# A change to a kernel

A Trainium2 kernel in raw Bass. Each change is traced through the code before it is run; then its result is given, and at the end why.

## The inputs

From the reference program:

~~~python
D_MODEL = 1024
BATCH = 1
SEQ = 512
DEPTH = 2
GRID_W = 64
CTX_LEN = 256
N_EVEN = (DEPTH + 1) // 2
N_ODD = DEPTH // 2
EPS = 1e-6
ML_HEADS = 4
ML_DK = 64
ML_DV = 128
ML_CHUNK = 64
SC_WIDTH = D_MODEL // 2
CONV_K = 3
HYB_SIZES = (ML_HEADS * ML_DK, ML_HEADS * ML_DK, ML_HEADS * ML_DV, ML_HEADS * ML_DV, 4 * ML_HEADS, SC_WIDTH, SC_WIDTH, SC_WIDTH)
HYB_IN = sum(HYB_SIZES)
HYB_OUT = ML_HEADS * ML_DV + SC_WIDTH
ATT_HEADS = 16
KV_HEADS = 4
HEAD_DIM = 64
ATT_IN = (ATT_HEADS + 2 * KV_HEADS) * HEAD_DIM
Q_BLOCK = 128
ROPE_THETA = 10000.0
MLP_HIDDEN = 4 * D_MODEL
DEPTH_2 = 1
CHUNK = 64
N_MEM = 256
SB_HEADS = 8
SB_HEAD_DIM = 64
SB_WIDTH = SB_HEADS * SB_HEAD_DIM
SB_BLOCK = 128
CONV_CH = 256
CONV_WIDTH = 31
SSM_CH = 256
SSM_GROUP = 16
SSM_GROUPS = SSM_CH // SSM_GROUP
SSM_STATE = 64
MIX_WIDTH = SB_WIDTH + CONV_CH + SSM_CH
IN_PROJ = 3 * SB_WIDTH + 2 * CONV_CH + SSM_CH
XA_HEADS = 4
XA_HEAD_DIM = D_MODEL // XA_HEADS
XA_WIDTH = XA_HEADS * XA_HEAD_DIM
def setup_inputs(seed=0):
    out = dict(first_inputs(seed))
    for name, value in second_inputs(seed + 1).items():
        if name != "x":
            out[name + "_2"] = value
    return out
def setup_inputs(seed=0):
    import zlib
    import numpy as np
    out = dict(_drawn_inputs(seed))
    spreads = {}
    factors = {'mlstm_norm_g': 6.261,
     'q_norm_g': 8.0,
     'k_norm_g': 8.0,
     'norm_mix_g_2': 6.666,
     'sb_q_norm_g_2': 8.0,
     'sb_k_norm_g_2': 8.0,
     'conv_dw_b_2': 7.826,
     'conv_ln_g_2': 8.0,
     'conv_ln_b_2': 8.0,
     'ssm_lam_re_2': 8.0,
     'ssm_lam_im_2': 3.111,
     'ssm_log_dt_2': 4.075,
     'ssm_b_re_2': 4.426,
     'ssm_b_im_2': 4.128,
     'ssm_c_re_2': 4.698,
     'ssm_c_im_2': 4.089,
     'branch_norm_g_2': 7.237,
     'norm_xa_g_2': 8.0,
     'norm_mem_g_2': 8.0,
     'xa_q_norm_g_2': 8.0,
     'xa_k_norm_g_2': 8.0,
     'norm_ffn_g_2': 8.0}
    for name, (base, spread) in spreads.items():
        noise = np.random.default_rng([zlib.crc32(name.encode()), seed]).standard_normal(out[name].shape)
        drawn = base * np.exp(spread * noise) if base else spread * noise
        out[name] = __import__('jax').numpy.asarray(drawn.astype(out[name].dtype))
    for name, factor in factors.items():
        out[name] = (out[name] * factor).astype(out[name].dtype)
    return out
~~~

## The kernel

This version passes the check below. Parts that the changes do not touch are left out, as marked.

~~~python
from contextlib import ExitStack
import numpy as np
import concourse.bass as bass
from concourse import mybir
F32 = mybir.dt.float32
F32R = mybir.dt.float32r
ALU = mybir.AluOpType
ACT = mybir.ActivationFunctionType
AX = mybir.AxisListType
P = 128
D = 1024
KC = D // P
NCTX = 256
NX = 512
NT = NCTX + NX
# ... lines 16 to 21 left out
ATT_HEADS, KV_HEADS, HEAD_DIM = 16, 4, 64
SB_HEADS = 8
CONV_W = 31
FFN_GROUPS = (8, 8, 6)
RING = 4
AHEAD = 3
RAW_RING = 2
TILE = KC * P
# ... lines 30 to 34 left out
ADA_PE = 12
ADA_ROWS = 4
C_ONE, C_ID, C_BLK, C_MF, C_MB, C_TRI, C_NEG, C_MS = range(8)
# ... lines 38 to 46 left out
PC = column_numbers([("ada_b", 96), ("n1g", 16), ("n2g", 16), ("conv_w", 12), ("mn_g", 4), ("gate_b", 4),
           ("qg", 1), ("kg", 1), ("mixg", 8), ("sbqg", 1), ("sbkg", 1), ("dww", 62), ("dwb", 2),
# ... lines 49 to 56 stand in the diff
    p += [("q0", "A")] * 2 + [("k0", "A")] * 2 + [("gate0", "V")] + [("v0", "W")] * 4
# ... lines 58 to 69 left out
def first(kind, nth=0):
    at = [i for i, (k, _) in enumerate(PLAN) if k == kind]
    return at[nth]
T_OUT1 = first("out1")
# ... lines 74 to 81 stand in the diff
        def S(name):
            if name not in sems:
                sems[name] = stack.enter_context(nc.semaphore(name))
            return sems[name]
        base = nc.sbuf_base + (-nc.sbuf_base) % 64
        at = [base]
        def sb(name, shape, dt=F32, offset=None):
            size = 4 * int(np.prod(shape[1:]))
            if offset is None:
                offset = at[0]
                at[0] += size + (-size) % 32
            assert offset + size <= nc.sbuf_usable_end, (name, offset, size)
            return nc.alloc_sbuf_tensor_at(name, shape, dt, offset=offset)
        X = sb("X", [P, KC, NT])
        ha_at = at[0]
# ... lines 97 to 101 left out
        ada_at = at[0]
# ... lines 103 to 114 left out
        ZERO = sb("ZERO", [P, 2])
        EPSC = sb("EPSC", [P, 2])
        arena = at[0]
# ... lines 118 to 135 left out
        PS = nc.alloc_psum_tensor("PS", [P, 8, 512], F32)
        def const(i, rows=P, cols=P):
            return CST[0:rows, i, 0:cols]
        def pc(col, n=1, rows=P):
            return PCT[0:rows, col:col + n]
        def H(k):
            return (HA if k < 4 else HB)[:, k % 4]
        def bank(slot, r):
            return PS[:, 2 * slot, 0:NCTX] if r == "c" else PS[:, 2 * slot + 1, 0:NX]
# ... lines 145 to 150 left out
        def of_norm(n, step, value):
            order = ["0a", "0b", "1a", "1b", "2a", "2b", "2c"]
            if step in ("sq", "acc"):
                order.insert(3, "2m")
            elif step in ("scaled", "hi", "lo"):
                order.insert(4, "2m")
            def count(x):
                if step == "acc" and x not in ("0a", "2m"):
                    return KC - 1
                return {"sum": 2, "rsqrt": 2, "root": 1}.get(step, KC)
            return sum(count(x) for x in order[:order.index(n)]) + value
# ... lines 162 to 220 left out
        KHL = sb("KHL", [P, KV_HEADS, NT], F32R, offset=arena + 32768)
        KH = sb("KH", [P, 2, NT], F32R, offset=arena + 63488)
        KL = sb("KL", [P, 2, NT], F32R, offset=cb_at)
# ... lines 224 to 228 left out
        HT = sb("HT", [P, NX], offset=arena + 69632)
# ... lines 230 to 256 left out
        HJOBS = [(1 + c, r, KA[:, c, REG[r][0]:REG[r][1]], PC["kg"], r == "x") for c in range(2) for r in "xc"]
# ... lines 258 to 262 left out
        ROPE_BANK, ROPE_SUM = [4, 6], 2
# ... lines 264 to 266 left out
        SMALL = sb("SMALL", [P, 1536], offset=ada_at)
        PRM = sb("PRM", [P, 24, KC], offset=prm_at)
# ... lines 269 to 273 left out
        UU = sb("UU", [P, 2, NX], offset=arena + 40960)
        CY = sb("CY", [P, 2, NX], offset=arena + 45056)
# ... lines 276 to 279 left out
        GR = sb("GR", [P, 2, NX], offset=arena + 67584)
        CH = sb("CH", [P, 2, NX + 32], offset=arena + 49152)
        YS = sb("YS", [P, 2, NX], offset=arena + 45056)
# ... lines 283 to 286 left out
        SPB = sb("SPB", [P, 1280], offset=arena + 63744)
# ... lines 288 to 300 stand in the diff
        HR3 = sb("HR3", [P, 2, NX], offset=arena + 36864)
        HT3 = sb("HT3", [P, 2, NX], offset=arena + 40960)
        XP = sb("XP", [P, 2, NCTX], offset=arena + 45056)
# ... lines 304 to 310 stand in the diff
# ... lines 311 to 316 left out
        GATE_BANK, VALUE_BANK = [7, 2], [0, 6]
# ... lines 318 to 326 left out
        jobs2 += [(10 + 2 * h, [(KM[:, 2 * h + i, :], PC["xkg"] + i) for i in range(2)], NCTX, C_ONE, 256) for h in range(4)]
        HEADS2 = Head("hm", jobs2, SQ2, HR2, HT2)
        HEADS3 = Head("hq", [(1 + 2 * h, [(XQ[:, 2 * h + i, :], PC["xqg"] + i) for i in range(2)], NX, C_ONE, 256)
                             for h in range(4)], SQ3, HR3, HT3)
# ... lines 331 to 336 stand in the diff
# ... lines 337 to 353 left out
        def _(sp):
            def load(dst, src, name):
                sp.dma_start(dst, src).then_inc(S(name), 16)
# ... lines 357 to 390 left out
            def stretch(t, end):
                if (end - t) // 16 > 0:
                    with sp.Fori(0, (end - t) // 16) as q:
                        for j in range(16):
                            weights(t + j, q)
                    t += (end - t) // 16 * 16
                for j in range(t, end):
                    weights(j)
            stretch(t, T_OUT1 + 1)
            def move(dst, src, name):
                sp.dma_start(dst.bitcast(F32), src.bitcast(F32)).then_inc(S(name), 16)
            for kv in range(KV_HEADS):
# ... lines 403 to 417 stand in the diff
                if n >= 3:
                    sp.wait_ge(S("att_scores"), 6 * (n - 2))
                move(QB[0:64, n % 3, :], QH[p, c, :], f"q_in{n % 3}")
# ... lines 421 to 437 stand in the diff
            sp.wait_ge(S("out_done"), 16 * KC)
        @block.gpsimd
        def _(pool):
            def low(t, q=0):
                pool.wait_ge(S("w_hi"), q * 4 + t + 1)
                for half in (slice(0, TILE // 2), slice(TILE // 2, TILE)):
                    a = pool.tensor_tensor(HL[:, t % RING, 1, half], RAW[:, t % RAW_RING, half],
                                           HL[:, t % RING, 0, half].bitcast(F32), ALU.subtract)
                a.then_inc(S("w_lo"), 1)
            def lows(t, end):
                if (end - t) // 4 > 0:
                    with pool.Fori(0, (end - t) // 4) as q:
                        for j in range(4):
                            low(t + j, q)
                    t += (end - t) // 4 * 4
                for j in range(t, end):
                    low(j)
            lows(0, 25 + AHEAD)
            pool.wait_ge(S("act_once"), ACT_ONCE["cols_read"])
            pool.wait_ge(S("tile_done"), 25)
# ... lines 458 to 484 left out
            def link(ins):
                linked[0] += 1
                ins.then_inc(S("pool_link"), 1)
                pool.wait_ge(S("pool_link"), linked[0])
            def tt(out, a, b, op):
                return pool.tensor_tensor(out, a, b, op)
            def turn_products(wide):
# ... lines 492 to 496 left out
                tt(TS_[:, :, wide:2 * wide], s0, wc, ALU.mult)
                link(tt(PX[:, 1, :, 0:wide], c0, ws, ALU.mult))
            def turn_sums(wide):
# ... lines 500 to 523 stand in the diff
# ... lines 524 to 564 left out
                mm.then_inc(S("tile_done"), 1)
# ... lines 566 to 581 left out
                            mm.then_inc(S("tile_done"), 1)
# ... lines 583 to 594 left out
                    mm.then_inc(S("tile_done"), 1)
# ... lines 596 to 624 left out
                    mm.then_inc(S("tile_done"), 1)
# ... lines 626 to 834 left out
            for i in range(1, SLOTS + 1):
# ... lines 836 to 838 left out
                for j, job in enumerate(HJOBS):
                    if job[0] == i - 1:
                        head_sum(j)
# ... lines 842 to 848 stand in the diff
# ... lines 849 to 866 left out
            def att_scores(n, kb):
                g, kv = 6 * n + kb, kv_of(n)
# ... lines 869 to 875 left out
            def att_values(g):
                n, kb = g // 6, g % 6
                kv = kv_of(n)
# ... lines 879 to 947 left out
            for i in range(SLOTS2):
# ... lines 949 to 958 left out
                for j, job in enumerate(HEADS2.jobs[:-1]):
                    if job[0] == i - 1:
# ... lines 961 to 993 stand in the diff
                if h == 0:
                    pe.wait_ge(S("hm_scaled"), 8)
                    pe.wait_ge(S("free_V"), freed_by["V"][T_OUT2])
                    pe.wait_ge(S("free_A"), freed_by["A"][T_OUT2])
                for i in (3, 2, 1, 0):
                    if h:
# ... lines 1000 to 1009 stand in the diff
                    values(h - 1)
                for i in (3, 2, 1, 0):
                    pe.wait_ge(S("sb_softplus"), 4 * h + 4 - i)
                    for j in range(i, 4):
                        mm = pe.matmul(PS[:, i, j * P:NX], const(C_TRI if j == i else C_NEG),
# ... lines 1015 to 1022 stand in the diff
                    pe.wait_ge(S("sb_out"), h // 2)
                for i in (3, 2, 1, 0):
                    pe.wait_ge(S("sb_weights"), 4 * h + 4 - i)
                    mm = pe.matmul(PS[p, 6, i * P:NX], VS[:, i, h * 64:h * 64 + 64],
                                   AB[:, h % 2, SB_OFF[i]:SB_OFF[i] + NX - i * P], start=(i == 3), stop=(i == 0),
# ... lines 1028 to 1035 stand in the diff
                g = MIX_GROUP[k]
# ... lines 1037 to 1047 stand in the diff
                                   start=(c == 0), stop=(c == 1))
                mm.then_inc(S("glu_done"), 1)
            pe.wait_ge(S("y_read"), 2)
# ... lines 1051 to 1131 left out
        def _(act):
# ... lines 1133 to 1137 left out
                    act.wait_ge(S("tile_done"), q * per["T"] + t - RING + 1)
# ... lines 1139 to 1141 left out
                act.wait_ge(S("tile_done"), q * per["T"] + t + 1)
            def evac(t, regions, dst, func=ACT.Copy, scale=1.0, sem="free_A"):
# ... lines 1144 to 1147 left out
            def square(n, k, lo, hi, sem, value):
                act.wait_ge(S(sem), value)
                if k >= 2:
                    act.wait_ge(S("norm_acc"), of_norm(n, "acc", k - 1))
                act.activation(SQ[:, k % 2, lo:hi], X[:, k, lo:hi], ACT.Square).then_inc(S("norm_sq"), 1)
# ... lines 1153 to 1254 left out
                            act.wait_ge(S("tile_done"), t)
# ... lines 1256 to 1328 left out
            act.wait_ge(S("tile_done"), 25)
# ... lines 1330 to 1374 left out
            def values_high():
                act.wait_ge(S("free_V"), freed_by["V"][T_OUT1 - 10])
# ... lines 1377 to 1381 left out
                act.activation(VH[:, :, :, 0:64], VA[:, :, :].rearrange("p b (k d) -> p b k d", d=64),
                               ACT.Copy).then_inc(S("act_once"), 1)
            def fixed_keys(k):
# ... lines 1385 to 1391 stand in the diff
                act.wait_ge(S("hn_ready"), j + 1)
                act.activation(HSPLIT[j][0], HJOBS[j][2], ACT.Copy).then_inc(S("hn_high"), 1)
# ... lines 1394 to 1406 left out
                    act.sem_inc(S("free_A"), 1)
# ... lines 1408 to 1420 left out
            def att_exp(g):
# ... lines 1422 to 1427 left out
                act.activation(high, full, ACT.Copy).then_inc(S("att_ph"), 1)
            def att_high(c):
                act.wait_ge(S("att_out"), 2 * c + 2)
                act.activation(H(c)[:, 0, NCTX:NT], RC[:, :], ACT.Copy).then_inc(S("att_high"), 1)
            for g in range(6 * ATT_HEADS):
# ... lines 1433 to 1436 left out
                if g % 6 == 4 and n >= 2 and n % 2 == 0:
# ... lines 1438 to 1444 stand in the diff
# ... lines 1445 to 1460 left out
                act.sem_inc(S("free_A"), 1)
            def heads_rsqrt(hd, j):
# ... lines 1463 to 1467 left out
                act.wait_ge(S(hd.name + "_rsqrt"), (3 if hd is HEADS2 else 2) * j + 1)
# ... lines 1469 to 1474 left out
# ... lines 1475 to 1481 stand in the diff
                act.activation(HT2[:, i, :], bank(t % 2, "x"), ACT.Exp, scale=-1.0).then_inc(S("free_A"), 1)
# ... lines 1483 to 1499 left out
                            act.wait_ge(S("tile_done"), t)
# ... lines 1501 to 1533 left out
            for h in range(SB_HEADS):
# ... lines 1535 to 1548 left out
                if h == 0:
                    for k in range(AHEAD):
                        high(t + k)
                for i in (3, 2, 1, 0):
# ... lines 1553 to 1558 stand in the diff
                if 2 <= k < 6:
                    act.wait_ge(S("sb_out"), k - 1)
                if k >= 6:
                    act.wait_ge(S("glu_out"), k - 5)
                if k >= 2:
                    act.wait_ge(S("mix_sum"), k - 1)
                act.activation(SQM[:, k % 2, :], mix_source(k), ACT.Square).then_inc(S("mix_square"), 1)
            def mix_root(g):
                act.wait_ge(S("mix_sum"), (2, 6, 8)[g])
# ... lines 1568 to 1669 left out
        def _(dve):
            linked = [0]
            def link(ins):
                linked[0] += 1
                ins.then_inc(S("dve_link"), 1)
                dve.wait_ge(S("dve_link"), linked[0])
# ... lines 1676 to 1753 left out
                    dve.wait_ge(S("tile_done"), t + m + 1)
# ... lines 1755 to 1763 left out
                    def low(j):
                        dve.wait_ge(S("hid_v"), q * 8 + 32 * layer + j + 1)
                        dve.wait_ge(S("hid_hi"), q * 8 + 32 * layer + j + 1)
                        dve.tensor_tensor(HID[:, j, 1, lo:hi], T2[:, j % 2, lo:hi],
                                          HID[:, j, 0, lo:hi].bitcast(F32), ALU.subtract).then_inc(S("hid_ready"), 1)
# ... lines 1769 to 1785 left out
                        dve.wait_ge(S("tile_done"), q * 16 + t0 + 8 + m + 1)
# ... lines 1787 to 1836 left out
                    dve.wait_ge(S("tile_done"), tiles)
# ... lines 1838 to 1846 left out
            def tt(out, a, b, op):
                return dve.tensor_tensor(out, a, b, op)
# ... lines 1849 to 1911 left out
            dve.wait_ge(S("tile_done"), 5)
# ... lines 1913 to 1961 left out
                dve.wait_ge(S("tile_done"), t + 2)
# ... lines 1963 to 2014 left out
            def state(n):
                d, b = ML_STEPS[n]
                if WITH_STATE[n]:
                    dve.wait_ge(S("state_sums"), states_until(n + 1))
                    for c in range(2):
                        for i in range(2):
                            p, o = slice(64 * i, 64 * i + 64), slice(i * (ML_DV + 1), (i + 1) * (ML_DV + 1))
                            a = dve.scalar_tensor_tensor(STATE[d][p, c, o], STATE[d][p, c, o], RHO[p, d, c, b:b + 1],
                                                         PS[p, STATE_BANK[c], o], ALU.mult, ALU.add)
                    a.then_inc(S("state_new"), 1)
# ... lines 2025 to 2056 left out
            dve.wait_ge(S("tile_done"), 25)
# ... lines 2058 to 2092 left out
            dve.wait_ge(S("tile_done"), t + 2)
# ... lines 2094 to 2219 left out
            dve.wait_ge(S("norm_hi"), of_norm("2a", "hi", KC))
            link(dve.memset(CH[:, :, 0:CONV_W - 1], 0.0))
            for i in range(2):
                dve.wait_ge(S("free_A"), freed_by["A"][t + 2 * i + 3])
                link(dve.tensor_scalar(HT2[:, i, :], HT2[:, i, :], 1.0, None, ALU.add))
                link(dve.reciprocal(HT2[:, i, :], HT2[:, i, :]))
                dve.wait_ge(S("tile_done"), t + 2 * i + 4)
                dve.tensor_tensor(CH[:, i, CONV_W - 1:CONV_W - 1 + NX], bank((t + 2 * i + 3) % 2, "x"), HT2[:, i, :],
                                  ALU.mult).then_inc(S("free_V"), 1)
            dve.wait_ge(S("free_V"), freed_by["V"][t + 6])
# ... lines 2230 to 2249 stand in the diff
                        w = pc(PC["dww"] + c * CONV_W + k)
                        src = CH[:, c, k:k + NX]
                        so_far = PS[:, TAP_BANK[c], :]
                        into = CY[:, c, :] if k == CONV_W - 1 else so_far
# ... lines 2254 to 2279 left out
            dve.wait_ge(S("cv_sum"), 1)
# ... lines 2281 to 2287 stand in the diff
            dve.sem_inc(S("cv_var_read"), 1)
            for c in range(2):
# ... lines 2290 to 2296 stand in the diff
            dve.tensor_tensor(CY[:, :, :], CY[:, :, :], CH[:, :, 0:NX], ALU.mult).then_inc(S("cv_act"), 1)
# ... lines 2298 to 2355 stand in the diff
                if h:
                    dve.wait_ge(S("sb_args"), 4 * h)
                for i in (3, 2, 1, 0):
                    dve.wait_ge(S("sb_ln"), 2 * h + 2)
                    o = slice(SB_OFF[i], SB_OFF[i] + NX - i * P)
                    dve.scalar_tensor_tensor(SPB[:, o], PS[:, i, i * P:NX], 0.0, AB[:, h % 2, o], ALU.max,
                                             ALU.add).then_inc(S("sb_softplus"), 1)
# ... lines 2363 to 2372 stand in the diff
# ... lines 2373 to 2383 left out
            def mix_low(k):
                m = MIX_ORDER[k]
                dve.wait_ge(S("mix_hi"), k + 1)
                dve.tensor_tensor(H(m)[:, 1, NCTX:NT], TB[:, k % 4, :], H(m)[:, 0, NCTX:NT].bitcast(F32),
                                  ALU.subtract).then_inc(S("mix_lo"), 1)
            def gate(c):
                dve.wait_ge(S("glu_exp"), 3 * c + 3)
# ... lines 2391 to 2398 stand in the diff
# ... lines 2399 to 2477 left out
                def low(j):
                    dve.wait_ge(S("hid_hi"), q * 8 + 64 + before + j + 1)
                    dve.tensor_tensor(HID[:, j, 1, x], VB[:, j % 2, x], HID[:, j, 0, x].bitcast(F32),
                                      ALU.subtract).then_inc(S("hid_ready"), 1)
# ... lines 2482 to 2490 left out
                    dve.wait_ge(S("tile_done"), q * per["T"] + t + 2 * j + 2)
# ... lines 2492 to 2501 left out
                    dve.wait_ge(S("tile_done"), q * per["T"] + t + 2 * n + m + 1)
# ... lines 2503 to 2520 left out
    rows = TILE // width * P
# ... lines 2522 to 2585 left out
def constants():
# ... lines 2587 to 2596 left out
# ... lines 2597 to 2609 stand in the diff
def rope_tables():
    half = HEAD_DIM // 2
    inv = np.float32(10000.0) ** (-np.arange(0, half, 2, dtype=np.float32) / np.float32(half))
# ... lines 2613 to 2618 left out
def kernel(**inputs):
    import concourse.bacc as bacc
    from concourse.bass_utils import run_bass_kernel_spmd
    x = {k: np.asarray(v) for k, v in inputs.items()}
    nc = bacc.Bacc("TRN2", target_bir_lowering=False, num_devices=1)
# ... lines 2624 to 2630 stand in the diff
        "x_in": features(np.concatenate([x["ctx"][0], x["x"][0]], axis=0)),
        "mem": features(x["mem_2"][0]),
        "c_vec": np.ascontiguousarray(vec),
# ... lines 2634 to 2641 stand in the diff
# ... lines 2642 to 2648 left out
~~~

## The check

Each version is built for the chip and then run in the instruction-level simulator with its race detector on. The run must end, and the outputs must be finite and agree with the reference within bounds. A version can fail by a data race, a semaphore race, a deadlock, NaN or inf, wrong values, a read of memory that it has not written, or a refusal by the build. The simulator fills memory that was never written with NaN and refuses most reads of bytes that still belong to an earlier tile. The race detector takes semaphore waits and drains, with what follows from them, as order. Queue order serves between TensorE's matmuls and transposes, except in the row-tile case below; on another engine it does not order a compute instruction's write after an earlier compute instruction's read, whatever the distance. It also counts as data races, when nothing orders them, two engines on one PSUM bank and 32-partition quadrant, reads included; two matmuls from different row tiles of one tiling mode into one bank and quadrant; and two Pool instructions in which different Q7 cores both read or both write the same 16 partitions, the cores being counted from each operand's start partition. A wait on an engine's compute instruction covers its earlier compute instructions. Most reads of SBUF or PSUM bytes last written under another tensor's name are refused, padding included.

## Change 1, to the kernel above

~~~diff
--- before.py
+++ after.py
@@ -49,8 +49,8 @@
            ("lng", 2), ("lnb", 2), ("brg", 8), ("xag", 8), ("memg", 8), ("xqg", 2), ("xkg", 2),
            ("ffng", 8), ("qs8", 1), ("lamr", 8), ("lami", 8), ("ldt", 8), ("ssd", 2)])
 ONCE = {n: i + 1 for i, n in enumerate(("eps_set", "prm_ready", "c_silu", "first_gains", "v_ones", "v_split"))}
-ACT_ONCE = {n: i + 1 for i, n in enumerate(("ada_row0", "ada_row1", "ada_row2", "rho_rows", "k_tok", "cols_read", "row_exp", "mask_set", "sel_set", "v_high", "att_fixed"))}
-PE_ONCE = {n: i + 1 for i, n in enumerate(("k_turn", "row_cols"))}
+ACT_ONCE = {n: i + 1 for i, n in enumerate(("ada_row0", "ada_row1", "ada_row2", "rho_rows", "k_tok", "cols_read", "row_exp", "mask_set", "sel_set", "v_high", "att_fixed", "lag_out"))}
+PE_ONCE = {n: i + 1 for i, n in enumerate(("k_turn", "row_cols", "lag_sums"))}
 PLAN = []
 def _plan():
     p = []
@@ -74,8 +74,11 @@
 T_U2 = first("u2")
 T_OUT2 = first("out2")
 T_TURNS = T_U2 - 24
+MOVED = {"keys": 16 * 5 * KV_HEADS, "u4": 16 * (5 * KV_HEADS + 16), "lags": 16 * (5 * KV_HEADS + 32),
+         "y": [16 * (5 * KV_HEADS + 48), 16 * (5 * KV_HEADS + 64)]}
+T_POWERS = T_U2 - 5
 LAST_TILE = len(PLAN)
-def block_program(nc, wstream, adastream, xin, mem, cvec, pcols, consts, ropes, ssm_b, ssm_c, small, out):
+def block_program(nc, wstream, adastream, xin, mem, cvec, pcols, consts, ropes, ssm, small, out):
     stack = ExitStack()
     with stack:
         sems = {}
@@ -288,13 +291,17 @@
         TC = sb("TC", [P, KC, P], offset=cb_at)
         TS_ = sb("TS_", [P, KC, P], offset=cb_at + 4096)
         BT = sb("BT", [P, 2, KC, P], offset=ha_at + 8192)
-        CC = sb("CC", [P, 2, KC, P], offset=ha_at + 16384)
-        BX = sb("BX", [P, 2, 4, P], offset=arena + 68864)
+        CP = sb("CP", [P, 2, KC, P], offset=ha_at + 16384)
+        SSM = sb("SSM", [P, 4, KC, 32], offset=arena + 68864)
+        PW = sb("PW", [P, 2, KC, 32], offset=ada_at + 6144)
+        KER = sb("KER", [P, 2, P], offset=ada_at + 6144)
+        LAG = sb("LAG", [P, KC, P], offset=ha_at + 32768)
+        U4 = sb("U4", [P, KC, P], offset=ha_at + 45056)
         PX = sb("PX", [P, 2, KC, 64], offset=arena + 67840)
         DTM = sb("DTM", [P, 2, NX], offset=ha_at + 24576)
-        IN = sb("IN", [P, 2, 2, NX], offset=ha_at + 28672)
-        ZZ = sb("ZZ", [P, 2, NX], offset=ha_at + 38912)
-        XX = sb("XX", [P, 2, NX], offset=ha_at + 43008)
+        IN = sb("IN", [P, 2, NX], offset=ha_at + 28672)
+        ZZ = sb("ZZ", [P, 2, NX], offset=ha_at + 36864)
+        XX = sb("XX", [P, 2, NX], offset=ha_at + 40960)
         RSG = sb("RSG", [P, 3, NX], offset=arena + 61440)
         XQ = sb("XQ", [P, KC, NX], offset=arena + 16384)
         SQ3 = sb("SQ3", [P, 2, NX], offset=arena + 32768)
@@ -304,7 +311,7 @@
         XT = sb("XT", [P, 2, 2, NX], offset=arena + 49152)
         VB = sb("VB", [P, 2, NT], offset=arena + 61440)
         (R_DT, R_MAG, R_TH, R_COS, R_SIN, R_FR, R_FI, R_W0C, R_W7N, R_W7C, R_W7S, R_T0, R_T1, R_T2, R_T3, R_AR,
-         R_AI) = range(17)
+         R_AI, R_LR, R_M4) = range(19)
         def prm(i, c=None):
             return PRM[:, i, :] if c is None else PRM[:, i, c:c + 1]
         MIX_ORDER = [4, 5, 0, 1, 2, 3, 6, 7]
@@ -331,6 +338,7 @@
         SM2 = sb("SM2", [P, 4, 16], offset=prm_at)
         SB_OFF = [0, 512, 896, 1152]
         SLOTS2 = 19
+        STATE_IN, LAGS, STATE_OUT, STATE_Y = [0, 1], 2, [4, 6], 6
         ML_STEPS = [(0, 0), (1, 1), (0, 1), (1, 0), (0, 2), (1, 5), (0, 3), (1, 4), (0, 4), (1, 3), (0, 5), (1, 2)]
         N_ML = len(ML_STEPS)
         SECOND = [any(b == ML_STEPS[i][1] for i in range(n)) for n, (_, b) in enumerate(ML_STEPS)]
@@ -403,15 +411,15 @@
                 if kv % 2 == 0:
                     sp.wait_ge(S("hn_low"), kv + 2)
                 p, c = slice(64 * (kv % 2), 64 * (kv % 2) + 64), kv // 2
-                move(KHL[0:64, kv, :], KH[p, c, :], "k_in")
-                move(KHL[64:P, kv, :], KL[p, c, :], "k_in")
+                move(KHL[0:64, kv, :], KH[p, c, :], "moved")
+                move(KHL[64:P, kv, :], KL[p, c, :], "moved")
                 for i in range(3):
                     s = 3 * kv + i
-                    move(H(s // 2)[0:64, s % 2, 0:256], KH[p, c, 256 * i:256 * i + 256], "k_in")
+                    move(H(s // 2)[0:64, s % 2, 0:256], KH[p, c, 256 * i:256 * i + 256], "moved")
                 if kv == 1:
                     stretch(T_OUT1 + 1, T_OUT1 + 3)
             stretch(T_OUT1 + 3, T_OUT1 + RING + 1)
-            sp.wait_ge(S("k_in"), 16 * 5 * KV_HEADS)
+            sp.wait_ge(S("moved"), MOVED["keys"])
             for n in range(ATT_HEADS):
                 p, c = slice(64 * (n % 2), 64 * (n % 2) + 64), n // 2
                 sp.wait_ge(S("hn_low"), 4 + c + 1)
@@ -421,17 +429,32 @@
                 move(QB[64:P, n % 3, :], QH[p, c, :], f"q_in{n % 3}")
                 move(QC[0:64, n % 3, :], QL[p, c, :], f"q_in{n % 3}")
             sp.wait_ge(S("att_values"), 6 * ATT_HEADS)
-            load(X[:, :, 0:NCTX], mem, "mem_in")
+            load(X[:, :, 0:NCTX], mem, "side_in")
             stretch(T_OUT1 + RING + 1, T_OUT1 + 8)
             sp.wait_ge(S("att_low"), ATT_HEADS // 2)
-            load(SMALL[:, :], small, "small_in")
-            stretch(T_OUT1 + 8, T_U2 + 8)
-            sp.wait_ge(S("norm_scaled"), of_norm("2m", "scaled", KC))
-            load(X[:, :, 0:NCTX], ssm_b, "b_in")
-            stretch(T_U2 + 8, T_OUT2 + RING)
+            load(SMALL[:, :], small, "side_in")
+            stretch(T_OUT1 + 8, T_POWERS - 2)
+            sp.wait_ge(S("turns_ready"), 1)
+            load(SSM[:, :, :, :], ssm, "side_in")
+            stretch(T_POWERS - 2, T_OUT2 + 2)
             sp.wait_ge(S("tile_done"), T_OUT2)
-            load(CC[:, :, :, :], ssm_c, "c2_in")
-            stretch(T_OUT2 + RING, LAST_TILE)
+            by_group = U4[:, :, :].rearrange("p (g q) n -> p q g n", q=4)
+            for q in range(4):
+                for i in range(4):
+                    move(by_group[32 * i:32 * i + 32, q], UU[32 * q:32 * q + 32, :, i * P:(i + 1) * P], "moved")
+            stretch(T_OUT2 + 2, T_OUT2 + RING + 1)
+            sp.wait_ge(S("act_once"), ACT_ONCE["lag_out"])
+            by_group = LAG[:, :, :].rearrange("p (g q) n -> p q g n", q=4)
+            for q in range(4):
+                for i in range(4):
+                    move(by_group[32 * i:32 * i + 32, q, :, 32 * i:P], KER[32 * q:32 * q + 32, :, 0:P - 32 * i], "moved")
+            for g in range(2):
+                sp.wait_ge(S("y_out"), g + 1)
+                for q in range(4):
+                    for i in range(4):
+                        move(X[32 * q:32 * q + 32, 4 + 2 * g + i // 2, i % 2 * P:(i % 2 + 1) * P],
+                             X[32 * i:32 * i + 32, 2 * g + q // 2, q % 2 * P:(q % 2 + 1) * P], "moved")
+            stretch(T_OUT2 + RING + 1, LAST_TILE)
             for m in range(KC):
                 sp.wait_ge(S("x_new"), of_norm("2c", "x_new", m + 1))
                 sp.dma_start(out[:, m, :], X[:, m, NCTX:NT]).then_inc(S("out_done"), 16)
@@ -500,24 +523,74 @@
                 c1, s1 = TC[:, :, wide:2 * wide], TS_[:, :, wide:2 * wide]
                 tt(c1, c1, PX[:, 0, :, 0:wide], ALU.subtract)
                 link(tt(s1, s1, PX[:, 1, :, 0:wide], ALU.add))
+                turn_square()
+            def turn_square():
                 tt(prm(R_T0), prm(R_W7C), prm(R_W7C), ALU.mult)
                 tt(prm(R_T1), prm(R_W7S), prm(R_W7S), ALU.mult)
                 link(tt(prm(R_T2), prm(R_W7C), prm(R_W7S), ALU.mult))
                 tt(prm(R_W7C), prm(R_T0), prm(R_T1), ALU.subtract)
                 link(tt(prm(R_W7S), prm(R_T2), prm(R_T2), ALU.add))
+            def each(i):
+                return prm(i).unsqueeze(2).to_broadcast([P, KC, 32])
+            def power_products(pr, pi, nr, ni, wr, wi):
+                tt(PW[:, 0], pi, each(wi), ALU.mult)
+                link(tt(PW[:, 1], pr, each(wi), ALU.mult))
+                tt(nr, pr, each(wr), ALU.mult)
+                link(tt(ni, pi, each(wr), ALU.mult))
+            def power_sums(nr, ni, conjugate=False):
+                tt(nr, nr, PW[:, 0], ALU.add if conjugate else ALU.subtract)
+                return tt(ni, ni, PW[:, 1], ALU.subtract if conjugate else ALU.add)
+            def into_state(i):
+                return [X[:, :, part * P + 32 * i:part * P + 32 * i + 32] for part in range(2)]
+            def out_of_state(i):
+                return [CP[:, part, :, 32 * i:32 * i + 32] for part in range(2)]
             pool.wait_ge(S("dve_once"), ONCE["prm_ready"])
             pool.wait_ge(S("att_low"), ATT_HEADS // 2)
             pool.memset(TC[:, :, 0:1], 1.0)
             pool.memset(TS_[:, :, 0:1], 0.0)
             pool.tensor_copy(prm(R_W7C), prm(R_COS))
             link(pool.tensor_copy(prm(R_W7S), prm(R_SIN)))
+            tt(prm(R_LR), prm(R_MAG), prm(R_COS), ALU.mult)
+            link(tt(prm(R_M4), prm(R_MAG), prm(R_MAG), ALU.mult))
+            link(tt(prm(R_M4), prm(R_M4), prm(R_M4), ALU.mult))
+            turn_square()
+            turn_square()
             for i in range(7):
                 turn_products(2 ** i)
                 low(T_TURNS + 2 * i)
                 turn_sums(2 ** i)
                 low(T_TURNS + 2 * i + 1)
             pool.sem_inc(S("turns_ready"), 1)
-            lows(T_TURNS + 14, T_OUT2 + AHEAD)
+            lows(T_TURNS + 14, T_POWERS)
+            pool.wait_ge(S("norm_scaled"), of_norm("2m", "scaled", KC))
+            pool.wait_ge(S("side_in"), 48)
+            br, bi = SSM[:, 0], SSM[:, 1]
+            power_products(br, bi, br, bi, R_FR, R_FI)
+            low(T_POWERS)
+            link(power_sums(br, bi))
+            low(T_POWERS + 1)
+            before = br, bi
+            for n in range(4):
+                now = into_state(3 - n)
+                power_products(*before, *now, R_LR, R_AI)
+                low(T_POWERS + 2 + 2 * n)
+                a = power_sums(*now)
+                link(a)
+                low(T_POWERS + 3 + 2 * n)
+                before = now
+            pool.sem_inc(S("powers"), 1)
+            lows(T_POWERS + 10, T_OUT2 + AHEAD)
+            pool.wait_ge(S("tile_done"), T_OUT2)
+            pool.memset(LAG[:, :, :], 0.0)
+            before = out_of_state(0)
+            pool.tensor_copy(before[0], SSM[:, 2])
+            link(tt(before[1], ZERO[:, 0:1].unsqueeze(2).to_broadcast([P, KC, 32]), SSM[:, 3], ALU.subtract))
+            for n in range(1, 4):
+                now = out_of_state(n)
+                power_products(*before, *now, R_LR, R_AI)
+                link(power_sums(*now, conjugate=True))
+                before = now
+            pool.sem_inc(S("powers"), 1)
             lows(T_OUT2 + AHEAD, LAST_TILE)
         @block.tensor
         def _(pe):
@@ -842,7 +915,7 @@
             keep_clock(20, 0)
             pe.wait_ge(S("hn_scaled"), len(HJOBS))
             pe.wait_ge(S("dve_once"), ONCE["v_split"])
-            pe.wait_ge(S("k_in"), 16 * 5 * KV_HEADS)
+            pe.wait_ge(S("moved"), MOVED["keys"])
             pe.wait_ge(S("act_once"), ACT_ONCE["att_fixed"])
             def rows_read(v):
                 if v >= 0 and v % 5 == 4:
@@ -961,33 +1034,50 @@
                         head_sums(HEADS2, j)
                 if i == 16:
                     conv_sum(0)
-            def state_in(c):
-                for i in range(2):
-                    if c == 0 and i == 0:
-                        pe.wait_ge(S("bt_ready"), 4)
-                    if c and i == 0:
-                        pe.wait_ge(S("bu_read"), c)
-                    mm = pe.matmul(PS[:, 4 + i, :], BT[:, i, c, :], UU[:, c // 4, :], start=True, stop=True)
+            def state_in(g):
+                if g == 0:
+                    pe.wait_ge(S("bt_ready"), 4)
+                    pe.wait_ge(S("moved"), MOVED["u4"])
+                else:
+                    pe.wait_ge(S("bu_read"), g)
+                for part in range(2):
+                    for c in range(4):
+                        mm = pe.matmul(PS[:, 4 + part, c * P:(c + 1) * P], BT[:, part, 4 * g + c, :], U4[:, 4 * g + c, :],
+                                       start=True, stop=True)
                 mm.then_inc(S("bu_done"), 1)
-            def state_out(c):
-                pe.wait_ge(S("states"), c + 1)
-                if c == 0:
-                    pe.wait_ge(S("c2_in"), 16)
-                if c == 4:
-                    pe.wait_ge(S("y_read"), 1)
-                for i in range(2):
-                    mm = pe.matmul(PS[:, 7, :], CC[:, i, c, :], XX[:, i, :], start=(c % 4 == 0 and i == 0),
-                                   stop=(c % 4 == 3 and i == 1))
+            def lag_products():
+                pe.wait_ge(S("powers"), 2)
+                pe.wait_ge(S("hm_scaled"), len(HEADS2.jobs))
+                for g in range(2):
+                    for part in range(2):
+                        for q in range(4):
+                            mm = pe.matmul(PS[32 * q:32 * q + 32, 7, g * P:(g + 1) * P], SSM[:, part, 4 * g + q, :],
+                                           CP[:, part, 4 * g + q, :], start=(part == 0), stop=(part == 1))
+                mm.then_inc(S("pe_once"), 1)
+            def state_out(g):
+                pe.wait_ge(S("states"), g + 1)
+                if g == 0:
+                    pe.wait_ge(S("moved"), MOVED["lags"])
+                    pe.wait_ge(S("act_once"), ACT_ONCE["lag_out"])
+                else:
+                    pe.wait_ge(S("y_out"), g)
+                for q in range(4):
+                    c, o = 4 * g + q, q * P
+                    pe.matmul(PS[:, 7, o:o + P], LAG[:, c, :], U4[:, c, :], start=True, stop=True)
+                    for part in range(2):
+                        mm = pe.matmul(PS[:, 7, o + 1:o + P], CP[:, part, c, :], XX[:, part, o:o + P - 1], start=False,
+                                       stop=True, skip_group_check=True)
                 mm.then_inc(S("y_done"), 1)
             for g in range(4):
-                pe.wait_ge(S("b_scaled"), 2)
+                pe.wait_ge(S("powers"), 1)
+                pe.wait_ge(S("hm_scaled"), len(HEADS2.jobs) - 1)
                 if g >= 2:
                     pe.wait_ge(S("bt_ready"), g - 1)
                 for i in range(4):
                     c, part = 4 * (g % 2) + i, g // 2
                     mm = pe.transpose(PS[:, 4 + g % 2, i * P:(i + 1) * P], X[:, c, part * P:(part + 1) * P], const(C_ID))
                 mm.then_inc(S("bt_done"), 1)
-            pe.wait_ge(S("small_in"), 16)
+            pe.wait_ge(S("side_in"), 32)
             conv_point(0)
             def stick(h):
                 p, c = slice(64 * (h % 2), 64 * (h % 2) + 64), h // 2
@@ -1000,10 +1090,11 @@
                         pe.wait_ge(S("sb_weights"), 4 * h - i)
                     lo = i * P
                     pe.matmul(PS[:, i, lo:NX], KS[p, c, lo:lo + P], QS[p, c, lo:NX], start=True, stop=True)
-                    pe.matmul(PS[:, i, lo:lo + P], const(C_ID), const(C_MS), start=False, stop=True,
+                for i in (3, 2, 1, 0):
+                    pe.matmul(PS[:, i, i * P:(i + 1) * P], const(C_ID), const(C_MS), start=False, stop=True,
                               skip_group_check=True).then_inc(S("sb_logits"), 1)
-                if h + 1 < KC:
-                    state_in(h + 1)
+                if h in STATE_IN:
+                    state_in(STATE_IN.index(h))
                 if h == 0:
                     conv_point(1)
                 else:
@@ -1015,8 +1106,10 @@
                                        SPB[:, SB_OFF[j]:SB_OFF[j] + NX - j * P], start=False, stop=True,
                                        skip_group_check=True)
                     mm.then_inc(S("sb_args"), 1)
-                if h:
-                    state_out(h - 1)
+                if h == LAGS:
+                    lag_products()
+                if h in STATE_OUT:
+                    state_out(STATE_OUT.index(h))
             def values(h):
                 p = slice(64 * (h % 2), 64 * (h % 2) + 64)
                 if h % 2 == 0 and h:
@@ -1028,8 +1121,6 @@
                                    skip_group_check=True)
                 mm.then_inc(S("sb_summed"), 1)
             for h in range(SB_HEADS):
-                if h == 0:
-                    state_in(0)
                 stick(h)
             values(SB_HEADS - 1)
             def mix_sum(k):
@@ -1037,11 +1128,9 @@
                 pe.wait_ge(S("mix_square"), k + 1)
                 pe.matmul(PS[:, MIX_BANK[g], :], const(C_ONE), SQM[:, k % 2, :], start=MIX_FIRST[k],
                           stop=MIX_LAST[k]).then_inc(S("mix_sum"), 1)
-            pe.wait_ge(S("bu_read"), KC)
-            for k in range(5):
+            pe.wait_ge(S("bu_read"), 2)
+            for k in range(6):
                 mix_sum(k)
-            state_out(7)
-            mix_sum(5)
             def glu(bank_, m):
                 for c in range(2):
                     mm = pe.matmul(PS[:, bank_, :], SMALL[:, 512 + c * 512 + m * P:512 + c * 512 + (m + 1) * P], YS[:, c, :],
@@ -1385,7 +1474,7 @@
                 act.activation(H(k)[64:P, :, 0:256], const(C_ID)[64:P, 64:65].unsqueeze(1).to_broadcast([64, 2, 256]), ACT.Copy)
             def fixed_queries():
                 act.activation(IDR[:, :], const(C_ID), ACT.Copy)
-                act.wait_ge(S("k_in"), 16 * 5 * KV_HEADS)
+                act.wait_ge(S("moved"), MOVED["keys"])
                 act.activation(QC[64:P, :, :], const(C_ID)[64:P, 0:1].unsqueeze(1).to_broadcast([64, 3, NX]),
                                ACT.Copy).then_inc(S("act_once"), 1)
             def head_high(j):
@@ -1438,7 +1527,7 @@
                     att_high((n - 2) // 2)
             att_high(ATT_HEADS // 2 - 1)
             for k in range(KC):
-                square("2m", k, 0, NCTX, "mem_in", 16)
+                square("2m", k, 0, NCTX, "side_in", 16)
             for i in range(8):
                 tile(t)
                 square("1b", i, NCTX, NT, "x_new", of_norm("1a", "x_new", i + 1))
@@ -1475,7 +1564,8 @@
             norm("2a", "x", None)
             for i in range(2):
                 tile(t)
-                act.activation(UU[:, i, :], bank(t % 2, "x"), ACT.Copy).then_inc(S("free_A"), 1)
+                act.activation(UU[:, i, :].rearrange("p (i j) -> p i j", i=4),
+                               bank(t % 2, "x").rearrange("p (j i) -> p i j", i=4), ACT.Copy).then_inc(S("free_A"), 1)
                 t += 1
             for i in range(2):
                 tile(t)
@@ -1553,6 +1643,15 @@
                     act.wait_ge(S("sb_args"), 4 * h + 4 - i)
                     act.activation(ab[:, SB_OFF[i]:SB_OFF[i] + NX - i * P], PS[:, i, i * P:NX],
                                    ACT.Exp).then_inc(S("sb_weights"), 1)
+                if h == LAGS:
+                    act.wait_ge(S("pe_once"), PE_ONCE["lag_sums"])
+                    act.activation(KER[:, :, :], PS[:, 7, 0:2 * P].rearrange("p (g n) -> p g n", n=P),
+                                   ACT.Copy).then_inc(S("act_once"), 1)
+                if h in STATE_OUT:
+                    g = STATE_OUT.index(h)
+                    act.wait_ge(S("y_done"), g + 1)
+                    act.activation(X[:, 2 * g:2 * g + 2, 0:NCTX], PS[:, 7, :].rearrange("p (a n) -> p a n", n=NCTX),
+                                   ACT.Copy).then_inc(S("y_out"), 1)
             def mix_square(k):
                 if k == 0:
                     act.wait_ge(S("cv_out"), 2)
@@ -2230,20 +2329,6 @@
             t += 6
             tap = [0]
             tapped = [0, 0]
-            def discretize(g):
-                if g == 0:
-                    dve.wait_ge(S("b_in"), 16)
-                b = [X[:, 4 * g:4 * g + 4, i * P:(i + 1) * P] for i in range(2)]
-                fr, fi = (prm(i)[:, 4 * g:4 * g + 4].unsqueeze(2).to_broadcast([P, 4, P]) for i in (R_FR, R_FI))
-                for i in range(2):
-                    a = dve.tensor_tensor(BX[:, i], b[1 - i], fi, ALU.mult)
-                link(a)
-                for i in range(2):
-                    a = dve.tensor_tensor(b[i], b[i], fr, ALU.mult)
-                link(a)
-                dve.tensor_tensor(b[0], b[0], BX[:, 0], ALU.subtract)
-                dve.tensor_tensor(b[1], b[1], BX[:, 1], ALU.add).then_inc(S("b_scaled"), 1)
-                dve.wait_ge(S("b_scaled"), g + 1)
             def taps(n):
                 for k in range(tap[0], min(tap[0] + n, CONV_W)):
                     for c in range(2):
@@ -2281,7 +2366,6 @@
             for c in range(2):
                 a = dve.scalar_tensor_tensor(CY[:, c, :], PS[:, 6, :], -1.0 / 256, CY[:, c, :], ALU.mult, ALU.add)
             a.then_inc(S("cv_centered"), 1)
-            discretize(0)
             heads_scale(HEADS2, len(HEADS2.jobs) - 1)
             dve.wait_ge(S("cv_rsqrt"), 2)
             newton([(HT2[:, 0, :], PS[:, 6, :], CH[:, 0, 0:NX])], 256)
@@ -2290,7 +2374,6 @@
                 a = refined(CY[:, c, :], CY[:, c, :], HT2[:, 0, :], 256)
             a.then_inc(S("cv_scaled"), 1)
             value_copies(0)
-            discretize(1)
             dve.wait_ge(S("cv_exp"), 2)
             link(dve.tensor_scalar(CH[:, :, 0:NX], CH[:, :, 0:NX], 1.0, None, ALU.add))
             link(dve.reciprocal(CH[:, :, 0:NX], CH[:, :, 0:NX]))
@@ -2298,58 +2381,42 @@
             dve.wait_ge(S("cv_act"), 1)
             value_copies(1)
             t = T_OUT2
-            def seg(x):
-                return x.rearrange("p b (s n) -> p (b s) n", n=P)
             def mark(ins):
                 linked[0] += 1
                 ins.then_inc(S("dve_link"), 1)
                 return linked[0]
             def done(n):
                 dve.wait_ge(S("dve_link"), n)
-            def table(x, c):
-                return x[:, c, :].unsqueeze(1).to_broadcast([P, 8, P])
+            def table(x, g):
+                return x[:, 4 * g:4 * g + 4, :].rearrange("p c n -> p (c n)").unsqueeze(1).to_broadcast([P, 2, NX])
+            def turn_in(g):
+                dve.wait_ge(S("bu_done"), g + 1)
+                dve.tensor_tensor(DTM[:, :, :], PS[:, 4:6, :], table(TS_, g), ALU.mult)
+                link(dve.tensor_tensor(IN[:, :, :], PS[:, 4:6, :], table(TC, g), ALU.mult))
+                dve.sem_inc(S("bu_read"), 1)
+                dve.tensor_tensor(IN[:, 0], IN[:, 0], DTM[:, 1, :], ALU.add)
+                link(dve.tensor_tensor(IN[:, 1], IN[:, 1], DTM[:, 0, :], ALU.subtract))
+            def state(g):
+                for c in range(4):
+                    mag = prm(R_M4, 4 * g + c).to_broadcast([P, P])
+                    o = slice(c * P, (c + 1) * P)
+                    for i in range(2):
+                        a = mark(dve.tensor_tensor_scan(ZZ[:, i, o], mag, IN[:, i, o], 0.0, ALU.mult, ALU.add))
+                done(a)
+            def turn_out(g):
+                if g:
+                    dve.wait_ge(S("y_done"), g)
+                dve.tensor_tensor(DTM[:, :, :], ZZ[:, :, :], table(TS_, g), ALU.mult)
+                link(dve.tensor_tensor(XX[:, :, :], ZZ[:, :, :], table(TC, g), ALU.mult))
+                dve.tensor_tensor(XX[:, 0, :], XX[:, 0, :], DTM[:, 1, :], ALU.subtract)
+                dve.tensor_tensor(XX[:, 1, :], XX[:, 1, :], DTM[:, 0, :], ALU.add).then_inc(S("states"), 1)
+                dve.wait_ge(S("states"), g + 1)
+            def state_y(g):
+                dve.wait_ge(S("moved"), MOVED["y"][g])
+                half = [x.rearrange("p (a n) -> p a n", n=NCTX) for x in (YS[:, g, :], UU[:, g, :])]
+                dve.scalar_tensor_tensor(half[0], half[1], pc(PC["ssd"] + g), X[:, 4 + 2 * g:6 + 2 * g, 0:NCTX], ALU.mult,
+                                         ALU.add).then_inc(S("y_read"), 1)
             dve.wait_ge(S("turns_ready"), 1)
-            link(dve.tensor_scalar(prm(R_W7N), prm(R_W7S), -1.0, None, ALU.mult))
-            def turn_in(c):
-                into = IN[:, c % 2]
-                dve.wait_ge(S("bu_done"), c + 1)
-                dve.tensor_tensor(seg(DTM[:, :, :]), seg(PS[:, 4:6, :]), table(TS_, c), ALU.mult)
-                link(dve.tensor_tensor(seg(into), seg(PS[:, 4:6, :]), table(TC, c), ALU.mult))
-                dve.sem_inc(S("bu_read"), 1)
-                dve.tensor_tensor(into[:, 0], into[:, 0], DTM[:, 1, :], ALU.add)
-                link(dve.tensor_tensor(into[:, 1], into[:, 1], DTM[:, 0, :], ALU.subtract))
-            def state(c):
-                mag = prm(R_MAG, c).to_broadcast([P, P])
-                first = [0.0, 0.0]
-                carried = 0
-                for s in range(4):
-                    o = slice(s * P, (s + 1) * P)
-                    if s:
-                        done(carried)
-                    re, im = (mark(dve.tensor_tensor_scan(ZZ[:, i, o], mag, IN[:, c % 2, i, o], first[i], ALU.mult, ALU.add))
-                              for i in range(2))
-                    if s < 3:
-                        zr, zi = (ZZ[:, i, (s + 1) * P - 1:(s + 1) * P] for i in range(2))
-                        done(re)
-                        turned = mark(dve.tensor_scalar(prm(R_T0)[:, 0:2], PRM[:, R_W7C:R_W7C + 2, c], zr, None, ALU.mult))
-                        done(turned)
-                        carried = mark(dve.scalar_tensor_tensor(prm(R_T1)[:, 0:2], PRM[:, R_W7N:R_W7N + 2, c], zi,
-                                                                prm(R_T0)[:, 0:2], ALU.mult, ALU.add))
-                        first = [prm(R_T1, 0), prm(R_T1, 1)]
-                done(im)
-                if c:
-                    dve.wait_ge(S("y_done"), c)
-                dve.tensor_tensor(seg(DTM[:, :, :]), seg(ZZ[:, :, :]), table(TS_, c), ALU.mult)
-                link(dve.tensor_tensor(seg(XX[:, :, :]), seg(ZZ[:, :, :]), table(TC, c), ALU.mult))
-                dve.tensor_tensor(XX[:, 0, :], XX[:, 0, :], DTM[:, 1, :], ALU.subtract)
-                dve.scalar_tensor_tensor(XX[:, 1, :], XX[:, 1, :], -1.0, DTM[:, 0, :], ALU.mult,
-                                         ALU.subtract).then_inc(S("states"), 1)
-                dve.wait_ge(S("states"), c + 1)
-            def state_y(i):
-                dve.wait_ge(S("y_done"), 4 * i + 4)
-                dve.scalar_tensor_tensor(YS[:, i, :], UU[:, i, :], pc(PC["ssd"] + i), PS[:, 7, :], ALU.mult,
-                                         ALU.add).then_inc(S("y_read"), 1)
-            turn_in(0)
             conv_copy(0)
             conv_copy(1)
             for h in range(SB_HEADS):
@@ -2363,10 +2430,9 @@
                 if h % 2 == 0 and h:
                     dve.wait_ge(S("sb_summed"), h)
                     dve.tensor_copy(QS[:, h // 2 - 1, :], PS[:, 6, :]).then_inc(S("sb_out"), 1)
-                if h + 1 < KC:
-                    turn_in(h + 1)
-                state(h)
-                if h == 4:
+                if h < 6:
+                    (turn_in, state, turn_out)[h % 3](h // 3)
+                if h == STATE_Y:
                     state_y(0)
             dve.wait_ge(S("sb_summed"), SB_HEADS)
             dve.tensor_copy(QS[:, 3, :], PS[:, 6, :]).then_inc(S("sb_out"), 1)
@@ -2391,8 +2457,9 @@
                 link(dve.scalar_tensor_tensor(GT[:, c, :], GT[:, c, :], 1.0, GR[:, c, :], ALU.add, ALU.mult))
                 link(dve.scalar_tensor_tensor(GR[:, c, :], GT[:, c, :], 2.0, GR[:, c, :], ALU.subtract, ALU.mult))
                 dve.wait_ge(S("glu_done"), 3 + c)
-                dve.scalar_tensor_tensor(UU[:, c, :], PS[:, VALUE_BANK[c], :], -1.0, GR[:, c, :], ALU.mult,
-                                         ALU.mult).then_inc(S("glu_out"), 1)
+                in_order = UU[:, c, :].rearrange("p (j i) -> p i j", i=4)
+                value, factor = (x.rearrange("p (i j) -> p i j", i=4) for x in (PS[:, VALUE_BANK[c], :], GR[:, c, :]))
+                dve.scalar_tensor_tensor(in_order, value, -1.0, factor, ALU.mult, ALU.mult).then_inc(S("glu_out"), 1)
             def gate_clamp(c):
                 dve.wait_ge(S("glu_done"), c + 1)
                 dve.tensor_scalar(GT[:, c, :], PS[:, GATE_BANK[c], :], CLAMP, None, ALU.max).then_inc(S("clamped"), 1)
@@ -2597,13 +2664,13 @@
     c[C_MS][s >= j] = -BIG
     return c.transpose(1, 0, 2).reshape(P, N_CONST * P)
 def ssm_arrays(x):
-    out = np.zeros((P, 4, KC, P), np.float32)
+    out = np.zeros((P, 4, KC, 32), np.float32)
     b = [x["ssm_b_re_2"][0], x["ssm_b_im_2"][0]]
     c = [x["ssm_c_re_2"][0].transpose(0, 2, 1), x["ssm_c_im_2"][0].transpose(0, 2, 1)]
     for i, a in enumerate(b + c):
         for g in range(16):
             rows = slice(64 * (g % 2), 64 * (g % 2) + 64)
-            out[rows, i, g // 2, 16 * (g % 8):16 * (g % 8) + 16] = a[g]
+            out[rows, i, g // 2, 16 * (g % 2):16 * (g % 2) + 16] = a[g]
     return out
 def small_weights(x):
     return np.concatenate([pack_tile(x["conv_pw2_w_2"][0])[:, :512], pack_tile(x["ssm_glu_w_2"][0])], axis=1)
@@ -2624,7 +2691,6 @@
     ada = np.stack([pack_tile(w) if i < ADA_PE else np.ascontiguousarray(w.T) for i, w in enumerate(
         x["ada_w"][l][:, i * P:(i + 1) * P] for l in range(2) for i in range(ADA_CHUNKS))])
     vec = np.stack([chunks(x["c"][0]), chunks(x["c_ctx"])], axis=2)
-    ssm = ssm_arrays(x)
     arrays = {
         "wstream": weight_stream(x),
         "adastream": ada,
@@ -2634,8 +2700,7 @@
         "pcols": parameter_columns(x),
         "consts": constants(),
         "ropes": rope_tables(),
-        "ssm_b": ssm[:, 0:2].transpose(0, 2, 1, 3).reshape(P, KC, 2 * P).copy(),
-        "ssm_c": ssm[:, 2:4].copy(),
+        "ssm": ssm_arrays(x),
         "small": small_weights(x),
     }
     args = []
~~~

### Trace

1. The hunks, in order.
 - Names: `lag_out` becomes act_once 12, `lag_sums` pe_once 3; `MOVED` = keys 320, u4 576, lags 832, y 1088 and 1344; `T_POWERS = T_U2 - 5`.
 - Buffers: CC becomes CP; BX goes; SSM, PW, KER, LAG, U4 are new; IN, ZZ, XX move; prm gains R_LR (17) and R_M4 (18) of 24.
 - SP: `k_in` becomes `moved`; `mem_in`, `small_in`, `b_in` become `side_in`; moves for U4, LAG and y.
 - Pool: angle squared twice, powers of lambda into X[0:256] and CP.
 - PE: `state_in`, `lag_products`, `state_out`, transposes, mask matmuls in a second loop, mix order.
 - ACT: permuted UU, KER copy, y copy into X.
 - DVE: `discretize` removed; `turn_in`, `state`, `state_y` rewritten, with `turn_out` split off from `state`; gate writes UU back in order.
 - Host: compact `ssm` array.

2. Space from ha_at: BT 8192-16384, CP 16384-24576, DTM 24576-28672, IN 28672-32768, LAG 32768-36864, ZZ to 40960, XX to 45056, U4 to 49152. HA and HB together are 8 x 6144 = 49152, so all fit and none overlap. SSM is arena+68864 to 72960, the old BX range, and SPB ends at 68864. PX (67840-71936) overlaps SSM, but the load follows `sp.wait_ge(S("turns_ready"), 1)`, after the last PX read. Other tenants of the top 1024 bytes stand in lines left out.

3. Algebra of the input side. `into_state(3 - n)` holds lambda^(n+1) B, so slot i holds lambda^(4-i) B. The scan state Z_j is therefore what time 4j+4 receives. `R_M4` is mag squared twice and W7 is squared twice, to 4 theta, before the table is built. One scan covers 128 columns, so no carry is needed. `turn_in` and `turn_out` rotate by minus and plus 4 theta j. These agree.

4. Algebra of the output side. CP[0] = Re C and CP[1] = -Im C; the conjugate form gives Re and -Im of C lambda^n. KER[32q+in, g, 32m+out] = Re(C lambda^m B). The LAG move puts m = i'-i at row block i, column block i'. For i=3 the source is 0:32 and the destination 96:128. The state product goes to columns o+1..o+127 from XX o..o+126, the shift needed. R_AI as mag*sin is set in left-out lines.

5. PSUM flags. In `state_out` each q starts with `start=True` on its own 128 columns and finishes before the next q. The Trainium skill's PSUM page says the start clears bits of the bank, not data, so q=1 leaves q=0's result. In `lag_products` the four q are four quadrants, whose bits are separate; g=1 begins after g=0 is complete. The mask matmul still finds bank i's bits set, because only other banks were started in between. Closed.

6. Permutation. ACT writes UU[i*128+j] = u[4j+i]. U4[32i+ch, 4g+q, j] takes UU[32q+ch, g, i*128+j]. y copies PS column q*128+j, row 32i+ch, to X chunk 2g+q//2. The move returns it to row 32q+ch, column i*128+j, in chunks 4+2g and 5+2g. YS is in UU's order and the gate's `(j i) -> p i j` undoes it. Correct.

7. Pool hazards. `power_products` links its second and fourth instructions, and each `power_sums` is linked before the next products rewrite PW. The scaling of `br, bi` in place reads both before the overwriting pair. `powers` rises after the last link. LAG's memset is covered by later links; CP and LAG wait for `tile_done` T_OUT2. KER overlies PW, but ACT writes it after `lag_sums`, which follows `powers` 2. The position of norm "2m" against T_POWERS is in left-out lines.

8. DVE hazards. DTM and IN: `turn_in` links the last reader, `state` ends in `done(a)`, and `turn_out` waits on `states`. XX for g=1 waits `y_done` 1 against PE reads. UU overwritten in the gate after `state_y` reads: PE waits `y_read` 2 before `glu_done`, which DVE awaits. Closed.

9. Can `side_in` be met by the wrong load? ACT waits for 16 (mem) at `square("2m", ...)`; small is loaded after `stretch(T_OUT1 + RING + 1, T_OUT1 + 8)`. With two raw slots, tile T_OUT1+5 needs high(T_OUT1+3), which by AHEAD=3 belongs to tile T_OUT1, after that square loop. The body of `weights` is left out, but the constants fit. PE's wait for 32 stands after `powers` 1, and Pool raised that after `side_in` 48, the full total. No ambiguity there.

10. Can `moved` be met by the wrong moves, for keys, u4 and lags? SP itself waits for 320. Lag moves follow `lag_out`, whose chain is ACT, `lag_sums`, PE at h=2, PE's earlier `state_in(0)` wait for 576. So u4 has landed before a lag move is issued. The y moves of g=0 follow `y_out` 1, whose PE matmuls waited for 832. Closed.

11. The same question for y of g=0 against g=1. SP runs `sp.wait_ge(S("y_out"), g + 1)` and then 16 moves on `moved`; between the groups there is only the wait for `y_out` 2. DVE waits `moved >= 1088` in `state_y(0)`, at the end of its h=6 trip. `y_out` 2 is ACT at h=6, after `y_done` 2. PE issues `state_out(1)` in `stick(6)` after `states` 2 (DVE h=5), `y_out` 1 and `sb_softplus` 28.

12. Does anything in that chain need DVE's 1088 wait? DVE's h=6 order is softplus to 28, then `sb_out` 3 after `sb_summed` 6, then `state_y(0)`. PE needs only softplus 28; `values(6)`, with its `sb_out` wait, is in `stick(7)`. ACT needs `sb_args` and `y_done`. So `y_out` 2 can be reached with `state_y(0)` still waiting, and SP then issues the second 16 moves.

13. Does queue order save it? The Trainium skill's DMA page states that completion is not FIFO per issuing engine, and that two DMAs in flight on one semaphore can let a wait pass on the later one's increments. Each 32-partition move posts parts from many engines. A value of 1088 can thus hold first-group increments missing and second-group ones in their place. Nobody observes the first group's full count before the second is issued. In usual timing the first group lands two heads earlier, so values would likely be right, but no wait records that order.

14. Remaining places. Bank 7: KER is read before `lag_out`, `state_out(0)` waits for it, and `state_out(1)` waits `y_out` 1. Banks 4 and 5: `bt_ready` 4, `bu_read` 1 and `bu_read` 2 guard them; the banks of the last HEADS2 job are left out. No cycle: SP waits for `lag_out` only after issuing tiles through T_OUT2+4, more than Pool's lows to T_OUT2+2 and ACT's highs at h=0 require.

15. Weighing. The arithmetic, layout and local links close. What remains is the semaphore `moved`: DVE's wait for 1088 and the second y group's increments are unordered, and the groups themselves are unordered. That is structural, on every schedule, although the detector might treat one queue's moves as ordered. Left-out lines (2m norm position, head banks) carry lesser risk. The forecast is a semaphore race on `moved` at `state_y(0)`.

Verdict before the run: it fails with a semaphore race (chance of passing: 36 in 100).

### Result

The version failed with a semaphore race.

~~~text
SemaphoreRace: SP (I-1123) increments semaphore 118:moved from 1088 to 1104 and is not ordered after DVE (I-20734)'s wait for it >= 1088, which can be met by SP (I-1106) (incremented it to 848), SP (I-1107) (incremented it to 864), SP (I-1108) (incremented it to 880), SP (I-1109) (incremented it to 896), SP (I-1110) (incremented it to 912), SP (I-1111) (incremented it to 928), SP (I-1112) (incremented it to 944), SP (I-1113) (incremented it to 960), SP (I-1114) (incremented it to 976), SP (I-1115) (incremented it to 992), SP (I-1116) (incremented it to 1008), SP (I-1117) (incremented it to 1024), SP (I-1118) (incremented it to 1040), SP (I-1119) (incremented it to 1056), SP (I-1120) (incremented it to 1072), SP (I-1121) (incremented it to 1088) and also by SP (I-1107) (incremented it to 864), SP (I-1108) (incremented it to 880), SP (I-1109) (incremented it to 896), SP (I-1110) (increment
~~~

## Trying a fix

Steps 11 to 13 found this fault. I-1106 to I-1121 are the first y group, I-20734 is DVE's wait in `state_y(0)`, and I-1123 opens the second group. A repair must make SP observe 1088 before I-1123; no extra semaphore is needed.

~~~diff
--- before.py
+++ after.py
@@ -450,4 +450,6 @@
                     move(by_group[32 * i:32 * i + 32, q, :, 32 * i:P], KER[32 * q:32 * q + 32, :, 0:P - 32 * i], "moved")
             for g in range(2):
+                if g:
+                    sp.wait_ge(S("moved"), MOVED["y"][g - 1])
                 sp.wait_ge(S("y_out"), g + 1)
                 for q in range(4):
~~~

With SP held until 1088, every second-group increment is ordered after all sixteen that DVE's wait counted, so none can stand in for them. The new wait depends only on moves already issued and on nothing from DVE, so it adds no cycle. The total of 1344 is unchanged. The remaining risk is a fault the early stop hid: the second y group, the gate's reordered write, or later reuse of these buffers in left-out lines. A pass is likely. Chance of passing: 82 in 100.

The patched version passed the check.

The pass confirms that seeing 1088 before the second y group removes the race; the patched version was not run on a chip. This cures the fault and gives up only the second group's overlap with the first one's flight. "A repair must make SP observe 1088" is too strong: an SP wait for `y_read` 1, or a semaphore per group, also supplies the order.

## Why change 1 failed

A later increment is safe when it is ordered after the wait, or after the increments that the wait counted; `y_out` gave neither. Before the change `state_y` waited for `y_done` and read PSUM, with no moves. The Trainium skill's DMA page says that completion is not FIFO per issuing engine, so a chip could let `state_y(0)` read parts of X early, though `y_out` 1 comes two heads before `y_out` 2.

The trace in hindsight. The forecast was right, and steps 11 to 13 decided it. Step 1 is wrong that IN moves: it stays at `ha_at + 28672` and only loses a dimension. The run settles step 15's doubt whether moves of one queue might count as ordered: here their increments on `moved` do not. Recounted, 320, 576, 832, 1088 and 1344 hold, as do `sb_softplus` 28 and `sb_out` 3 at h=6. Step 9 on `side_in` leaned on the left-out body of `weights`, step 4 on left-out R_AI, and step 7 on the unseen position of the 2m norm; the patched version supports them without proving them. No second fault showed.

To carry over. When several batches of DMAs count on one semaphore, check that each batch is issued only after every waiter on the earlier batch's total has passed, or after that total has been seen, by the issuer or by a wait that is ordered before the issue, as in step 10; or that the waiter on the earlier total is itself ordered after a wait for the full total, as in step 9. A wait on the data's producer gives this only where the producer is itself ordered after such a wait.
